# A change to a kernel

A Trainium2 kernel in Tile for eight cores. Each change is traced through the code before it is run; then its result is given, and at the end why.

## The inputs

From the reference program:

~~~python
D_MODEL = 2048
BATCH = 1
SEQ = 256
DEPTH = 1
HEAD_DIM = 128
A_GROUPS = 4
A_WIDTH = A_GROUPS * HEAD_DIM
CHUNK = 128
B_HEADS = 4
DILATED_PAIRS = ((128, 1), (512, 4), (2048, 16))
C_HEADS = 8
C_KV_HEADS = 2
C_GROUP = C_HEADS // C_KV_HEADS
CMP_LEN = 32
CMP_STRIDE = 16
SEL_LEN = 64
SEL_TOP = 16
WIN_LEN = 512
NSA_QBLOCK = 64
BAND_BLOCK = 128
MIX_WIDTH = A_WIDTH + (B_HEADS + C_HEADS) * HEAD_DIM
IN_SPLITS = (2 * A_WIDTH,
             3 * B_HEADS * HEAD_DIM,
             C_HEADS * HEAD_DIM,
             2 * C_KV_HEADS * HEAD_DIM,
             2 * C_KV_HEADS * HEAD_DIM,
             2 * C_KV_HEADS * HEAD_DIM,
             3 * C_HEADS)
IN_WIDTH = sum(IN_SPLITS)
N_MEM = 256
X_HEADS = 4
X_WIDTH = X_HEADS * HEAD_DIM
D_FF = 4 * D_MODEL
EPS = 1e-6
NEG_INF = -1e30
kernel_name = 'hybrid_gmlp_dilated_nsa_decoder'
_drawn_inputs = setup_float32
def setup_float32(seed: int = 0) -> dict:
    key = jax.random.key(0)
    ks = jax.random.split(key, 24)
    f32 = jnp.float32
    def normal(k, shape, scale):
        return jax.random.normal(k, shape, f32) * scale
    def gain(k, shape):
        return 1.0 + normal(k, shape, 0.02)
    L = DEPTH
    return {
        'x': normal(ks[0], (BATCH, SEQ, D_MODEL), 1.0),
        'mem': normal(ks[1], (BATCH, N_MEM, D_MODEL), 1.0),
        'norm_mix': gain(ks[2], (L, D_MODEL)),
        'w_in': normal(ks[3], (L, D_MODEL, IN_WIDTH), D_MODEL ** -0.5),
        'gmlp_ln_g': gain(ks[4], (L, A_WIDTH)),
        'gmlp_ln_b': normal(ks[5], (L, A_WIDTH), 0.02),
        'gmlp_w_s': normal(ks[6], (L, A_GROUPS, CHUNK, CHUNK), CHUNK ** -0.5),
        'gmlp_b_s': gain(ks[7], (L, A_GROUPS, CHUNK)),
        'cmp_pos': normal(ks[8], (L, CMP_LEN, HEAD_DIM), 0.02),
        'cmp_k_w1': normal(ks[9], (L, CMP_LEN * HEAD_DIM, HEAD_DIM), (CMP_LEN * HEAD_DIM) ** -0.5),
        'cmp_k_w2': normal(ks[10], (L, HEAD_DIM, HEAD_DIM), HEAD_DIM ** -0.5),
        'cmp_v_w1': normal(ks[11], (L, CMP_LEN * HEAD_DIM, HEAD_DIM), (CMP_LEN * HEAD_DIM) ** -0.5),
        'cmp_v_w2': normal(ks[12], (L, HEAD_DIM, HEAD_DIM), HEAD_DIM ** -0.5),
        'w_out': normal(ks[13], (L, MIX_WIDTH, D_MODEL), 0.5 * MIX_WIDTH ** -0.5),
        'norm_xattn': gain(ks[14], (L, D_MODEL)),
        'norm_mem': gain(ks[15], (L, D_MODEL)),
        'xattn_wq': normal(ks[16], (L, D_MODEL, X_WIDTH), D_MODEL ** -0.5),
        'xattn_wkv': normal(ks[17], (L, D_MODEL, 2 * X_WIDTH), D_MODEL ** -0.5),
        'xattn_wo': normal(ks[18], (L, X_WIDTH, D_MODEL), 0.5 * X_WIDTH ** -0.5),
        'norm_mlp': gain(ks[19], (L, D_MODEL)),
        'w_up': normal(ks[20], (L, D_MODEL, D_FF), D_MODEL ** -0.5),
        'w_down': normal(ks[21], (L, D_FF, D_MODEL), 0.5 * D_FF ** -0.5),
        'final_norm': gain(ks[22], (D_MODEL,)),
    }
def setup_float32(seed=0):
    import zlib
    import numpy as np
    out = dict(_drawn_inputs(seed))
    spreads = {}
    factors = {'norm_mix': 8.0,
     'gmlp_ln_g': 8.0,
     'gmlp_ln_b': 8.0,
     'gmlp_b_s': 8.0,
     'cmp_pos': 29.976,
     'norm_xattn': 8.0,
     'norm_mem': 8.0,
     'norm_mlp': 17.63,
     'final_norm': 8.076}
    for name, (base, spread) in spreads.items():
        noise = np.random.default_rng([zlib.crc32(name.encode()), seed]).standard_normal(out[name].shape)
        drawn = base * np.exp(spread * noise) if base else spread * noise
        out[name] = jnp.asarray(drawn.astype(out[name].dtype))
    for name, factor in factors.items():
        out[name] = (out[name] * factor).astype(out[name].dtype)
    return out
def setup_inputs():
    return {k: jnp.asarray(v).astype(jnp.bfloat16) for k, v in setup_float32(0).items()}
~~~

## The kernel

This version passes the check below. Parts that the changes do not touch are left out, as marked.

~~~python
import math
from concourse import mybir
import concourse.bass as bass
BF = mybir.dt.bfloat16
FH = mybir.dt.float16
F32 = mybir.dt.float32
I32 = mybir.dt.int32
AF = mybir.ActivationFunctionType
OP = mybir.AluOpType
AX = mybir.AxisListType
G8 = [list(range(8))]
EPS = 1e-6
NEG = -1e30
SC = 128 ** -0.5
def input_shard_spec():
    c = ("core_a", "core_b", "hbm")
    return {
        "mem": (None, "core_a", None),
        "xattn_wkv": (None, None, ("core_b", "hbm")),
        "w_out": (None, None, c),
        "w_up": (None, None, c),
        "w_down": (None, c, None),
# ... lines 23 to 32 left out
def kernel(tc, ins, outs):
    nc = tc.nc
    V, A, P, T, S = nc.vector, nc.scalar, nc.gpsimd, nc.tensor, nc.sync
    out = outs[0]
    def dep(inst, on):
        tc.add_manual_dep(
            inst.ins, on.ins.name,
            mybir.DependencyInfo(mybir.DependencyClass.Sync, mybir.DependencyReason.DATA),
            reason="pace",
        )
    def mm(o, l, r, start, stop, **k):
        return T.matmul(o, lhsT=l, rhs=r, start=start, stop=stop, **k)
    pid = S.partition_id()
    pidv = V.partition_id()
    E = mybir.EngineType
    def bnd(e, lo, hi):
        return nc.s_assert_within(e, lo, hi, skip_runtime_bounds_check_because="a function of the core index, in range for 0..7")
    from contextlib import ExitStack
    with ExitStack() as st:
        cst = st.enter_context(tc.sbuf_pool(name="cst", bufs=1))
        wk = st.enter_context(tc.sbuf_pool(name="wk", bufs=2))
        ps = st.enter_context(tc.psum_pool(name="ps", bufs=2))
# ... lines 55 to 57 left out
        s1p = s1.__enter__()
        def T_(shape, dt, name, pool=None, **k):
            return (pool or cst).tile(shape, dt, name=name, **k)
        def acc(shape, dt=F32, name="acc"):
            return ps.tile(shape, dt, name=name, tag="acc", bufs=4)
        def tp(shape, dt=F32, name="tp"):
            return ps.tile(shape, dt, name=name, tag="tp", bufs=2)
# ... lines 65 to 69 left out
        A.dma_start(out=rows[:], in_=ins["norm_mix"][0].rearrange("(k p) -> k p", p=128))
# ... lines 71 to 93 left out
        idb = T_([128, 128], BF, "idb")
# ... lines 95 to 105 left out
        eps = T_([128, 1], F32, "eps")
# ... lines 107 to 114 left out
        V.tensor_copy(pif[:], pi[:])
        KTall = T_([128, 8, 512], FH, "KTall")
        Nall = T_([128, 8, 256], FH, "Nall")
        Qall = T_([128, 8, 64], FH, "Qall")
        HPall = T_([128, 8, 60], F32, "HPall")
        KVm = T_([128, 8, 256], FH, "KVm")
        mixA = T_([128, 8, 256], FH, "mixA")
        mixC = T_([128, 8, 256], FH, "mixC")
        QP = T_([128, 8, 128], F32, "QP")
        SSr = T_([1, 8, 32], F32, "SSr")
        OA = T_([128, 8, 128], FH, "OA")
        X2R = T_([128, 2, 256], F32, "X2R")
        X2a = [T_([128, 8, 256], BF, f"X2a{i}") for i in range(2)]
        PR = [T_([128, 8, 256], BF, f"PR{i}") for i in range(2)]
        recv = [KTall, Nall, Qall, HPall, KVm, mixA, mixC, QP, SSr, OA, X2R, *X2a, *PR]
        cc = st.enter_context(tc.collective(replica_groups=G8, shared_outs=[t[:] for t in recv], sems=len(recv) + 2))
        nsem = [0]
        def send(dst, src, **pat):
            s = cc.sems[nsem[0]]
            nsem[0] += 1
            inc = cc.remote_dma_broadcast_einops(dst[:], src, remote_sem=s, **pat)
            cc.wait_inc(s, inc, acquire=[dst[:]])
        AG = dict(repeat="R p f -> S p R f")
# ... lines 138 to 140 left out
        bsb = T_([128, 64], BF, "bsb")
# ... lines 142 to 155 left out
        def warm(n, w=512):
            pw = ps.tile([128, 512], F32, name="warm", tag="wm", bufs=1)
            for i in range(n):
                mm(pw[:, 0:w], onb[:], wz[:, 0:w], True, True)
        prt = tp([128, 16], BF, "prt")
        T.transpose(prt[:], rows[:, :], idb[0:16, 0:16])
        warm(6)
        def ln_exp(o, l, i, scale):
            A.activation(l, i, AF.Ln, bias=eps[:], scale=scale)
            A.activation(o, l, AF.Exp, scale=-0.5)
        rsl = T_([128, 8], F32, "rsl")
        ss = T_([128, 8], F32, "ss")
        junk = [T_([128, 1024], BF, f"junk{i}", s1p) for i in range(2)]
        def sq_V(src, col):
            V.scalar_tensor_tensor(junk[0][:, 0:1024], src, 1.0, src, OP.mult, OP.mult, accum_out=ss[:, col:col + 1])
        def sq_A(src, col, n=1024):
            A.activation(junk[1][:, 0:n], src, AF.Square, accum_out=ss[:, col:col + 1])
        def dgm(i, name):
            if True:
                V.tensor_add(ss[:, 2 * i:2 * i + 1], ss[:, 2 * i:2 * i + 1], ss[:, 2 * i + 1:2 * i + 2])
            ln_exp(rsl[:, 2 * i + 1:2 * i + 2], rsl[:, 2 * i:2 * i + 1], ss[:, 2 * i:2 * i + 1], 1.0 / 2048)
            dg = T_([128, 128], FH, name, s1p)
            def rest():
                V.tensor_scalar(dg[:], idf[:], rsl[:, 2 * i + 1:2 * i + 2], None, OP.mult)
            return dg, rest
        def xT(src, dg, q):
            pt = acc([128, 4, 128], name="pt")
            for k in range(4):
                mm(pt[:, k, :], src[:, 512 * q + 128 * k:512 * q + 128 * k + 128], dg[:], True, True)
            return pt
        def ev_V(d, pt, gain, q):
            V.tensor_tensor(d, pt[:], gain[:, 4 * q:4 * q + 4].unsqueeze(2).to_broadcast([128, 4, 128]), OP.mult)
        def ev_A(d, pt, gain, q):
            for k in range(4):
                A.activation(d[:, k, :], pt[:, k, :], AF.Copy, scale=gain[:, 4 * q + k:4 * q + k + 1])
        hT = T_([128, 16, 256], FH, "hT", s1p)
        mT = T_([128, 16, 128], FH, "mT", s1p)
# ... lines 193 to 204 left out
        ktm = T_([128, 2, 256], FH, "ktm")
        pks = [tp([128, 256], name="pk") for b in range(2)]
        def kmm(h, q, first, last):
            for b in range(2):
                for k in range(4 * q, 4 * q + 4):
                    mm(pks[b][:, 128 * h:128 * h + 128], wkt[:, k, 128 * b:128 * b + 128], hT[:, k, 128 * h:128 * h + 128], first and k == 4 * q, last and k == 4 * q + 3)
# ... lines 211 to 226 left out
        for q in (1, 0, 3, 2):
            kmm(1, q, q == 1, q == 2)
        A.copy(ktm[:, 0, :], pks[0][:])
        kev = V.tensor_copy(ktm[:, 1, :], pks[1][:])
        send(KTall, ktm[:].rearrange("p b t -> p (b t)"), **AG)
        xcol = T_([128, 2, 256], BF, "xcol")
        wo_sb = T_([128, 16, 256], BF, "wo_sb")
        w1k = T_([128, 4, 128], BF, "w1k")
        w1v = T_([128, 4, 128], BF, "w1v")
        w2k = T_([128, 128], BF, "w2k")
        w2v = T_([128, 128], BF, "w2v")
        m_sb = T_([128, 2048], BF, "m_sb", s1p, tag="x_sb")
        wkv = T_([128, 16, 256], BF, "wkv", s1p, tag="wkt")
        wq = T_([128, 2, 512], BF, "wq")
        wxo = T_([128, 4, 256], BF, "wxo")
        wup = T_([128, 16, 1024], BF, "wup")
        def load(o, i, after):
            d = S.dma_start(out=o, in_=i)
            dep(d, after)
        def load_up(i, after):
            wu = ins["w_up"][0].rearrange("(r b p) n -> p b r n", p=128, b=2)
            load(wup[:].rearrange("p (r b) n -> p b r n", b=2)[:, i // 4, 2 * (i % 4):2 * (i % 4) + 2, :], wu[:, i // 4, 2 * (i % 4):2 * (i % 4) + 2, :], after)
# ... lines 249 to 256 left out
        cq = T_([128, 2], F32, "cq")
# ... lines 258 to 269 left out
        cntB = T_([128, 256], FH, "cntB")
        V.scalar_tensor_tensor(cntB[:], dsel[:], 0.0, c6[:], OP.is_ge, OP.mult)
        mB = T_([128, 256], BF, "mB")
# ... lines 273 to 278 left out
        rv = T_([128, 1], F32, "rv")
# ... lines 280 to 289 left out
        qtm = T_([128, 8, 2, 2, 16], FH, "qtm")
        for b in range(2):
# ... lines 292 to 297 left out
            for k in range(16):
                mm(pk[:], wqt[:, k, 128 * b:128 * b + 128], hT[:, k, :], k == 0, k == 15)
            src = pk[:].rearrange("p (h s j) -> p s h j", h=2, s=8)
            if b == 0:
                A.activation(qtm[:, :, b, :, :], src, AF.Copy, scale=cq[:, 0:1])
            else:
                qev = V.tensor_scalar(qtm[:, :, b, :, :], src, cq[:, 0:1], None, OP.mult)
        send(Qall, qtm[:].rearrange("p s b h j -> p s (b h j)"), **A2A)
        load(wgt[:], win[:, :, 5120:5144], qev)
        rowsT = T_([128, 32], F32, "rowsT")
        V.tensor_copy(rowsT[:], prt2[:])
        lng, lnb, pos = rowsT[:, 0:4], rowsT[:, 4:8], rowsT[:, 8:12]
        gmem, gxat, gmlp = rowsT[:, 12:28], rowsT[:, 28:30], rowsT[:, 30:32]
        wsT = T_([128, 4, 16], BF, "wsT")
# ... lines 312 to 319 left out
        C0 = 2.0 * math.sqrt(2.0 / math.pi)
        def gelu_sig(xc, xx):
            V.scalar_tensor_tensor(xx, xc, C0 * 0.044715, xc, OP.mult, OP.mult)
            V.scalar_tensor_tensor(xx, xx, C0, xc, OP.add, OP.mult)
            A.activation(xx, xx, AF.Exp, scale=-1.0)
            A.activation(xx, xx, AF.Ln, bias=1.0)
            A.activation(xx, xx, AF.Exp, scale=-1.0)
        nbm = T_([128, 2, 128], FH, "nbm")
        pn = acc([128, 2, 128], name="pn")
        for h in range(2):
            for k in range(16):
                mm(pn[:, h, :], hT[:, k, 128 * h:128 * h + 128], wnb[:, k, :], k == 0, k == 15)
        hp = T_([128, 60], F32, "hp")
        ph = tp([128, 60], name="ph")
        for i in range(2):
            for j in range(4):
                mm(ph[:, 30 * i:30 * i + 30], (w1k, w1v)[i][:, j, :], kcg[:, i, :, :, j].rearrange("p g n -> p (g n)"), j == 0, j == 3)
        nbx = T_([128, 256], F32, "nbx", s1p, tag="u1")
        nbs = T_([128, 256], F32, "nbs", s1p, tag="u2")
        pnf = pn[:].rearrange("p h n -> p (h n)")
        V.tensor_scalar(nbx[:], pnf, -7.5, None, OP.max)
        V.scalar_tensor_tensor(nbs[:], nbx[:], C0 * 0.044715, nbx[:], OP.mult, OP.mult)
        V.scalar_tensor_tensor(nbs[:], nbs[:], C0, nbx[:], OP.add, OP.mult)
        hev = V.tensor_copy(hp[:], ph[:])
        send(HPall, hp[:], **AG)
        A.activation(nbs[:], nbs[:], AF.Exp, scale=-1.0)
        A.activation(nbs[:], nbs[:], AF.Ln, bias=1.0)
        A.activation(nbs[:], nbs[:], AF.Exp, scale=-1.0)
        nev = V.scalar_tensor_tensor(nbm[:].rearrange("p h n -> p (h n)"), nbs[:], cq[:, 1:2], pnf, OP.max, OP.mult)
        send(Nall, nbm[:].rearrange("p b t -> p (b t)"), **AG)
        vT = T_([128, 2, 2, 2, 128], FH, "vT")
        pvt = tp([128, 8, 128], FH, "pvt")
        for i in range(2):
            for g in range(2):
                for h in range(2):
                    T.transpose(pvt[:, 4 * i + 2 * g + h, :], KTall[:, 5 + 2 * i, 256 * g + 128 * h:256 * g + 128 * h + 128], idh[:])
        Qs = Qall[:, 2:8, :].rearrange("p r (b t) -> p (r b) t", b=2)
        qg = [Qall[:, 4 + 2 * g:6 + 2 * g, :].rearrange("p r t -> p (r t)") for g in range(2)]
        sc = []
        for g in range(2):
            pS = acc([128, 2, 256], name="pS")
            for i in range(2):
                mm(pS[:, i, :], qg[g], KTall[:, 4 + 2 * i, 256 * g:256 * g + 256], True, False)
                mm(pS[:, i, :], idb[:], mC[:], False, True)
            sc.append(pS)
        pSd = acc([128, 256], name="pSd")
        for h in range(4):
            mm(pSd[32 * h:32 * h + 32, :], Qs[:, h, :], KTall[:, h // 2, 256 * (h % 2):256 * (h % 2) + 256], True, False, tile_position=(0, 32 * h))
            mm(pSd[32 * h:32 * h + 32, :], idb[:, 32 * h:32 * h + 32], mB[:], False, True, tile_position=(0, 32 * h))
        pg = tp([128, 2, 3], name="pg")
        for h in range(4):
            for k in range(16):
                mm(pg[32 * h:32 * h + 32, :, :], hO[:, k, :],
                   wgt[:, k, :].rearrange("p (g r b) -> p g r b", g=2, r=4)[:, :, h, :],
                   k == 0, k == 15, tile_position=(0, 32 * h))
        pw1 = tp([128, 64], name="pw1")
        mm(pw1[:], onb[:], wsT[:].rearrange("p g t -> p (g t)"), True, True)
        nm = T_([128, 8], F32, "nm")
        den = T_([128, 8], F32, "den")
        wgh = T_([128, 8], F32, "wgh")
        pb_ = [T_([128, 2, 256], FH, f"pb{g}") for g in range(3)]
        V.tensor_reduce(nm[:, 4:5], pSd[:], AX.X, OP.max, negate=True)
        A.activation(pb_[2][:, 0, :], pSd[:], AF.Exp, bias=nm[:, 4:5])
        load(m_sb[:], ins["mem"][0], nev)
        load(w2k[:], ins["cmp_k_w2"][0], nev)
        load(w2v[:], ins["cmp_v_w2"][0], nev)
        load(wkv[:], ins["xattn_wkv"][0].rearrange("(k p) n -> p k n", p=128), nev)
        load(xcol[:], ins["x"][0].rearrange("(h p) n -> p h n", p=128)[:, :, bass.ds(pid * 256, 256)], hev)
        for i in range(2):
            load(wo_sb[:, 8 * i:8 * i + 8, :], ins["w_out"][0].rearrange("(k p) n -> p k n", p=128)[:, 8 * i:8 * i + 8, :], hev)
        load(wq[:], ins["xattn_wq"][0].rearrange("(k p) n -> p k n", p=128), hev)
        load(wxo[:], ins["xattn_wo"][0].rearrange("(k p) n -> p k n", p=128), hev)
        for g in range(2):
            V.tensor_reduce(nm[:, 2 * g:2 * g + 2], sc[g][:], AX.X, OP.max, negate=True)
            for i in range(2):
                A.activation(pb_[g][:, i, :], sc[g][:, i, :], AF.Exp, bias=nm[:, 2 * g + i:2 * g + i + 1], accum_out=den[:, 2 * g + i:2 * g + i + 1])
            if g == 0:
                V.scalar_tensor_tensor(pb_[2][:, 1, :], pb_[2][:, 0, :], 1.0, cntB[:], OP.mult, OP.mult, accum_out=den[:, 4:5])
        A.copy(vT[:].rearrange("p a b c d -> p (a b c d)"), pvt[:].rearrange("p a b -> p (a b)"))
        sq_V(m_sb[:, 0:1024], 4)
        V.reciprocal(wgh[:, 4:5], den[:, 4:5])
        V.tensor_scalar(pb_[2][:, 1, :], pb_[2][:, 1, :], wgh[:, 4:5], None, OP.mult)
        ptd = tp([128, 2, 128], FH, "ptd")
        for i in range(2):
            T.transpose(ptd[:, i, :], pb_[2][:, 1, 128 * i:128 * i + 128], idh[:])
        pTd = T_([128, 2, 128], FH, "pTd")
        gt = T_([128, 6], F32, "gt")
        V.tensor_scalar(gt[:], pg[:].rearrange("p g b -> p (g b)"), -40.0, None, OP.max)
        A.activation(gt[:], gt[:], AF.Exp, scale=-1.0)
        A.activation(gt[:], gt[:], AF.Ln, bias=1.0)
        A.activation(gt[:], gt[:], AF.Exp, scale=-1.0)
        A.copy(pTd[:], ptd[:])
        ux = Qall[:, 0:2, :]
        uc = T_([128, 2, 64], F32, "uc")
        ug = T_([128, 2, 64], F32, "ug")
        V.tensor_scalar(uc[:], ux, -7.5, None, OP.max)
        V.reciprocal(wgh[:, 0:4], den[:, 0:4])
        gelu_sig(uc[:], ug[:])
        V.tensor_tensor(wgh[:, 0:4].rearrange("p (g i) -> p g i", g=2), wgh[:, 0:4].rearrange("p (g i) -> p g i", g=2), gt[:].rearrange("p (g i) -> p g i", g=2)[:, :, 1:3], OP.mult)
        pO2 = ps.tile([128, 256], F32, name="pO2", tag="po", bufs=1)
        mm(pO2[:], zb[:], wz[:, 0:256], True, False, skip_group_check=True)
        pOs = [pO2[:, 0:128], pO2[:, 128:256]]
        for g in range(2):
            pt = tp([128, 4, 128], FH, "ptt")
            for i in range(2):
                V.tensor_scalar(pb_[g][:, i, :], pb_[g][:, i, :], wgh[:, 2 * g + i:2 * g + i + 1], None, OP.mult)
                for h in range(2):
                    T.transpose(pt[:, 2 * i + h, :], pb_[g][:, i, 128 * h:128 * h + 128], idh[:])
            pT = T_([128, 4, 128], FH, f"pT{g}")
            A.copy(pT[:], pt[:])
            pO = pOs[g]
            for i in range(2):
                for h in range(2):
                    mm(pO, vT[:, i, g, h, :], pT[:, 2 * i + h, :], False, False, skip_group_check=True)
            if g == 0:
                sq_A(m_sb[:, 1024:2048], 5)
        gz = gt[:].rearrange("p (g i) -> p g i", g=2)[:, :, 0]
        V.tensor_scalar(gz, gz, rv[:], None, OP.mult)
        V.tensor_tensor(ug[:], ug[:], ux, OP.mult)
        bia = T_([128, 4, 16], F32, "bia")
        for g in range(4):
            V.scalar_tensor_tensor(bia[:, g, :], pw1[:, 16 * g:16 * g + 16], lnb[:, g:g + 1], bsb[:, 16 * g:16 * g + 16], OP.mult, OP.add)
        u4 = ug[:].rearrange("p r (b c t) -> p (r b) c t", b=2, c=2)
        ua = T_([128, 4, 2, 16], F32, "ua")
        ub = T_([128, 4, 2, 16], F32, "ub")
        V.tensor_tensor(ua[:].rearrange("p g c t -> p g (c t)"), ug[:].rearrange("p r (b x) -> p (r b) x", b=2), lng.unsqueeze(2).to_broadcast([128, 4, 32]), OP.mult)
        V.tensor_tensor(ub[:], u4, bia[:].unsqueeze(2).to_broadcast([128, 4, 2, 16]), OP.mult)
        mix = T_([128, 16, 32], FH, "mix")
        pOd = acc([128, 128], name="pOd")
        for h in range(4):
            for i in range(2):
                mm(pOd[:, 32 * h:32 * h + 32], Nall[:, 4 + h, 128 * i:128 * i + 128], pTd[:, i, 32 * h:32 * h + 32], i == 0, i == 1)
        A.copy(mix[:, 4:8, :].rearrange("p a b -> p (a b)"), pOd[:])
        vh = T_([128, 2, 512], FH, "vh", s1p)
        st6 = T_([128, 2, 4, 6], F32, "st6")
        mv = T_([128, 2, 2], F32, "mv")
        vl = T_([128, 4], F32, "vl")
        vin = [Nall[:, 0:4, 128 * c:128 * c + 128] for c in range(2)]
        hs = T_([128, 60], F32, "hs")
        h2 = T_([128, 60], F32, "h2")
        h3 = T_([128, 60], F32, "h3")
        def bn(c, gs):
            for g in gs:
                V.bn_stats(st6[:, c, g, :], vin[c][:, g, :])
            if gs[-1] == 3:
                V.bn_aggr(mv[:, c, :], st6[:, c, :, :])
        def vnorm(c):
            V.tensor_scalar(vh[:, c, :].rearrange("p (g f) -> p g f", g=4), vin[c], mv[:, c, 0:1], vl[:, 2 * c + 1:2 * c + 2], OP.subtract, OP.mult)
        V.tensor_reduce(hs[:], HPall[:].rearrange("p r f -> p f r"), AX.X, OP.add)
        bn(0, [0])
        V.tensor_scalar(h3[:], hs[:], -7.5, None, OP.max)
        bn(0, [1])
        V.scalar_tensor_tensor(h2[:], h3[:], C0 * 0.044715, h3[:], OP.mult, OP.mult)
        bn(0, [2])
        V.scalar_tensor_tensor(h2[:], h2[:], C0, h3[:], OP.add, OP.mult)
        A.activation(h2[:], h2[:], AF.Exp, scale=-1.0)
        A.activation(h2[:], h2[:], AF.Ln, bias=1.0)
        A.activation(h2[:], h2[:], AF.Exp, scale=-1.0)
        bn(0, [3])
        ln_exp(vl[:, 1:2], vl[:, 0:1], mv[:, 0, 1:2], 1.0)
        bn(1, [0, 1, 2, 3])
        ln_exp(vl[:, 3:4], vl[:, 2:3], mv[:, 1, 1:2], 1.0)
        hk = T_([128, 60], FH, "hk")
        V.tensor_tensor(hk[:], h2[:], hs[:], OP.mult)
        vnorm(0)
        vnorm(1)
        pkc = tp([128, 30], name="pkc")
        mm(pkc[:], w2k[:], hk[:, 0:30], True, True)
        pvc = tp([15, 2, 128], name="pvc")
        for g in range(2):
            mm(pvc[:, g, :], hk[:, 30 + 15 * g:45 + 15 * g], w2v[:], True, True)
        kc = T_([128, 30], FH, "kc")
        V.tensor_copy(kc[:], pkc[:])
        vc = T_([15, 2, 128], FH, "vc")
        A.copy(vc[:], pvc[:])
        psv = acc([128, 4, 2, 16], name="psv")
        for c in range(2):
            for g in range(4):
                mm(psv[:, g, c, :], vh[:, c, 128 * g:128 * g + 128], wsT[:, g, :], True, True)
        mTq = lambda q: mT[:, 4 * q:4 * q + 4, :]
        pSc = acc([128, 2, 15], name="pSc")
        for g in range(2):
            mm(pSc[:, g, :], qg[g], kc[:, 15 * g:15 * g + 15], True, False)
            mm(pSc[:, g, :], idb[:], mK[:], False, True)
        V.tensor_tensor(ua[:], psv[:], ua[:], OP.mult)
        V.tensor_reduce(nm[:, 6:8], pSc[:], AX.X, OP.max, negate=True)
        pc_ = T_([128, 2, 15], FH, "pc_")
        for g in range(2):
            A.activation(pc_[:, g, :], pSc[:, g, :], AF.Exp, bias=nm[:, 6 + g:7 + g], accum_out=den[:, 6 + g:7 + g])
        V.tensor_tensor(mix[:, 0:4, :].rearrange("p a b -> p (a b)").bitcast(BF), ua[:].rearrange("p g c t -> p (g c t)"), ub[:].rearrange("p g c t -> p (g c t)"), OP.add)
        send(mixA, mix[:, 0:8, :].rearrange("p a b -> p (a b)"), **AG)
        V.reciprocal(wgh[:, 6:8], den[:, 6:8])
        V.tensor_tensor(wgh[:, 6:8], wgh[:, 6:8], gz, OP.mult)
        V.tensor_tensor(pc_[:], pc_[:], wgh[:, 6:8].unsqueeze(2).to_broadcast([128, 2, 15]), OP.mult)
        warm(2)
        ptc = tp([15, 2, 128], FH, "ptc")
        for g in range(2):
            T.transpose(ptc[:, g, :], pc_[:, g, :], idh[:])
        pcT = T_([15, 2, 128], FH, "pcT")
        V.tensor_copy(pcT[:], ptc[:])
        for g in range(2):
            mm(pOs[g], vc[:, g, :], pcT[:, g, :], False, True, skip_group_check=True)
        V.tensor_copy(mix[:, 8:12, :].rearrange("p a b -> p (a b)"), pOs[0])
        mev = A.copy(mix[:, 12:16, :].rearrange("p a b -> p (a b)"), pOs[1])
        send(mixC, mix[:, 8:16, :].rearrange("p a b -> p (a b)"), **AG)
        for i in range(3):
            load_up(i, mev)
        dgM, drM = dgm(2, "dgM")
        drM()
        pm = [xT(m_sb[:], dgM, q) for q in range(2)]
        ev_V(mTq(0), pm[0], gmem, 0)
        ev_A(mTq(1), pm[1], gmem, 1)
        pm += [xT(m_sb[:], dgM, q) for q in range(2, 4)]
        ev_V(mTq(2), pm[2], gmem, 2)
        ev_A(mTq(3), pm[3], gmem, 3)
# ... lines 535 to 537 left out
        pxs = []
        def proj(b, fs):
            for f in fs:
                src = (mixA if f < 8 else mixC)[:, :, 32 * (f % 8):32 * (f % 8) + 32]
                if f < 4:
                    src = src.bitcast(BF)
                mm(pxs[b][:].rearrange("p r h j -> p r (h j)"), wo_sb[:, f, 128 * b:128 * b + 128], src, False, f == 15, skip_group_check=True)
        for b in range(2):
            pxs.append(acc([128, 8, 2, 16], name="px"))
            for h in range(2):
                mm(pxs[b][:, :, h, :], xcol[:, h, 128 * b:128 * b + 128], idb[:].rearrange("p (r j) -> p r j", r=8), h == 0, False, skip_group_check=True)
            proj(b, range(8))
        def kvproj(b):
            pk = acc([128, 128], name="pkv")
            for k in range(16):
                mm(pk[:], wkv[:, k, 128 * b:128 * b + 128], mT[:, k, :], k == 0, k == 15)
            return pk
        kvm = T_([128, 2, 128], FH, "kvm")
        V.tensor_copy(kvm[:, 0, :], kvproj(0)[:])
        A.copy(kvm[:, 1, :], kvproj(1)[:])
        send(KVm, kvm[:].rearrange("p b t -> p (b t)"), **AG)
        for b in range(2):
            proj(b, range(8, 16))
            pxf = pxs[b][:].rearrange("p r h j -> p (r h j)")
            V.tensor_scalar(x1g[:, b, :], pxf, gxat[:, b:b + 1], None, OP.mult)
            A.activation(sq[:, b, :], pxf, AF.Square)
# ... lines 564 to 576 left out
        A.copy(ssm[:].rearrange("p r t -> p (r t)"), pss[:])
        send(SSr, ssm[:], **A2A)
        x1gf = T_([128, 2, 256], F32, "x1gf")
        for b in range(2):
# ... lines 581 to 617 left out
        pOx = ps.tile([128, 128], F32, name="pOx", tag="po", bufs=1)
# ... lines 619 to 644 left out
        wdn = late.tile([128, 8, 2048], BF, name="wdn")
        for i in range(8):
            load(wdn[:, i:i + 1, :], ins["w_down"][0].rearrange("(k p) n -> p k n", p=128)[:, i:i + 1, :], x2ev)
        hid = late.tile([128, 8, 2, 128], BF, name="hid")
        pus = {}
        def up(f, b):
            if b == 0:
                pus[f] = acc([128, 8, 2, 16], name="pu")
            for r in range(8):
                mm(pus[f][:].rearrange("p r h j -> p (r h j)"), wup[:, 2 * r + b, 128 * f:128 * f + 128], X2a[b][:, r, :], b == 0 and r == 0, b == 1 and r == 7)
        def act(f):
            rl = wk.tile([128, 8, 2, 16], F32, name="rl", tag="rl")
            A.activation(rl[:], pus[f][:], AF.Relu)
            V.tensor_tensor(hid[:, f, :, :].rearrange("p h (r j) -> p r h j", r=8), rl[:], rl[:], OP.mult)
        for f in range(4):
            up(f, 0)
        x2t = late.tile([128, 2, 256], F32, name="x2t")
# ... lines 662 to 682 left out
        gf = late.tile([128, 256], F32, name="gf")
# ... lines 684 to 692 left out
        part = late.tile([128, 2, 2048], BF, name="part")
        YA = [t[:].bitcast(BF) for t in (mixA, mixC)]
        def down(h, c):
            pd = acc([128, 512], name="pd")
            for k in range(8):
                mm(pd[:], hid[:, k, h, :], wdn[:, k, 512 * c:512 * c + 512], k == 0, k == 7)
            (A.copy if c % 2 == 0 else V.tensor_copy)(part[:, h, 512 * c:512 * c + 512], pd[:])
# ... lines 700 to 716 left out
        def ship(h):
            send(PR[h], part[:, h, :], rearrange="R (S p) (f n) -> S (p f) R n", sizes=dict(p=16, f=8))
# ... lines 719 to 727 left out
~~~

## The check

Each version is built for the chip and then run in the instruction-level simulator with its race detector on. The run must end, and the outputs must be finite and agree with the reference within bounds. A version can fail by a data race, a semaphore race, a deadlock, NaN or inf, wrong values, a read of memory that it has not written, or a refusal by the build. The simulator fills memory that was never written with NaN and refuses most reads of bytes that still belong to an earlier tile. Tile gives a tile its slot at its first write; tiles of one tag take their slots in the order in which the code first writes them, while other ready work may be reordered; a deadlock over slots is found when the kernel is built.

## Change 1, to the kernel above

~~~diff
--- before.py
+++ after.py
@@ -114,7 +114,7 @@
         pif = T_([128, 1], F32, "pif")
         V.tensor_copy(pif[:], pi[:])
         KTall = T_([128, 8, 512], FH, "KTall")
-        Nall = T_([128, 8, 256], FH, "Nall")
+        Nall = T_([128, 8, 280], FH, "Nall")
         Qall = T_([128, 8, 64], FH, "Qall")
         HPall = T_([128, 8, 60], F32, "HPall")
         KVm = T_([128, 8, 256], FH, "KVm")
@@ -227,7 +227,7 @@
         for q in (1, 0, 3, 2):
             kmm(1, q, q == 1, q == 2)
         A.copy(ktm[:, 0, :], pks[0][:])
-        kev = V.tensor_copy(ktm[:, 1, :], pks[1][:])
+        kev = A.copy(ktm[:, 1, :], pks[1][:])
         send(KTall, ktm[:].rearrange("p b t -> p (b t)"), **AG)
         xcol = T_([128, 2, 256], BF, "xcol")
         wo_sb = T_([128, 16, 256], BF, "wo_sb")
@@ -298,12 +298,11 @@
             for k in range(16):
                 mm(pk[:], wqt[:, k, 128 * b:128 * b + 128], hT[:, k, :], k == 0, k == 15)
             src = pk[:].rearrange("p (h s j) -> p s h j", h=2, s=8)
-            if b == 0:
-                A.activation(qtm[:, :, b, :, :], src, AF.Copy, scale=cq[:, 0:1])
-            else:
-                qev = V.tensor_scalar(qtm[:, :, b, :, :], src, cq[:, 0:1], None, OP.mult)
+            qev = A.activation(qtm[:, :, b, :, :], src, AF.Copy, scale=cq[:, 0:1])
         send(Qall, qtm[:].rearrange("p s b h j -> p s (b h j)"), **A2A)
         load(wgt[:], win[:, :, 5120:5144], qev)
+        load(w2k[:], ins["cmp_k_w2"][0], qev)
+        load(w2v[:], ins["cmp_v_w2"][0], qev)
         rowsT = T_([128, 32], F32, "rowsT")
         V.tensor_copy(rowsT[:], prt2[:])
         lng, lnb, pos = rowsT[:, 0:4], rowsT[:, 4:8], rowsT[:, 8:12]
@@ -324,7 +323,7 @@
             A.activation(xx, xx, AF.Exp, scale=-1.0)
             A.activation(xx, xx, AF.Ln, bias=1.0)
             A.activation(xx, xx, AF.Exp, scale=-1.0)
-        nbm = T_([128, 2, 128], FH, "nbm")
+        nbm = T_([128, 280], FH, "nbm")
         pn = acc([128, 2, 128], name="pn")
         for h in range(2):
             for k in range(16):
@@ -334,19 +333,14 @@
         for i in range(2):
             for j in range(4):
                 mm(ph[:, 30 * i:30 * i + 30], (w1k, w1v)[i][:, j, :], kcg[:, i, :, :, j].rearrange("p g n -> p (g n)"), j == 0, j == 3)
+        hev = A.copy(hp[:], ph[:])
+        send(HPall, hp[:], **AG)
+        load(xcol[:], ins["x"][0].rearrange("(h p) n -> p h n", p=128)[:, :, bass.ds(pid * 256, 256)], hev)
         nbx = T_([128, 256], F32, "nbx", s1p, tag="u1")
         nbs = T_([128, 256], F32, "nbs", s1p, tag="u2")
         pnf = pn[:].rearrange("p h n -> p (h n)")
         V.tensor_scalar(nbx[:], pnf, -7.5, None, OP.max)
-        V.scalar_tensor_tensor(nbs[:], nbx[:], C0 * 0.044715, nbx[:], OP.mult, OP.mult)
-        V.scalar_tensor_tensor(nbs[:], nbs[:], C0, nbx[:], OP.add, OP.mult)
-        hev = V.tensor_copy(hp[:], ph[:])
-        send(HPall, hp[:], **AG)
-        A.activation(nbs[:], nbs[:], AF.Exp, scale=-1.0)
-        A.activation(nbs[:], nbs[:], AF.Ln, bias=1.0)
-        A.activation(nbs[:], nbs[:], AF.Exp, scale=-1.0)
-        nev = V.scalar_tensor_tensor(nbm[:].rearrange("p h n -> p (h n)"), nbs[:], cq[:, 1:2], pnf, OP.max, OP.mult)
-        send(Nall, nbm[:].rearrange("p b t -> p (b t)"), **AG)
+        gelu_sig(nbx[:], nbs[:])
         vT = T_([128, 2, 2, 2, 128], FH, "vT")
         pvt = tp([128, 8, 128], FH, "pvt")
         for i in range(2):
@@ -355,6 +349,10 @@
                     T.transpose(pvt[:, 4 * i + 2 * g + h, :], KTall[:, 5 + 2 * i, 256 * g + 128 * h:256 * g + 128 * h + 128], idh[:])
         Qs = Qall[:, 2:8, :].rearrange("p r (b t) -> p (r b) t", b=2)
         qg = [Qall[:, 4 + 2 * g:6 + 2 * g, :].rearrange("p r t -> p (r t)") for g in range(2)]
+        pSd = acc([128, 256], name="pSd")
+        for h in range(4):
+            mm(pSd[32 * h:32 * h + 32, :], Qs[:, h, :], KTall[:, h // 2, 256 * (h % 2):256 * (h % 2) + 256], True, False, tile_position=(0, 32 * h))
+            mm(pSd[32 * h:32 * h + 32, :], idb[:, 32 * h:32 * h + 32], mB[:], False, True, tile_position=(0, 32 * h))
         sc = []
         for g in range(2):
             pS = acc([128, 2, 256], name="pS")
@@ -362,156 +360,115 @@
                 mm(pS[:, i, :], qg[g], KTall[:, 4 + 2 * i, 256 * g:256 * g + 256], True, False)
                 mm(pS[:, i, :], idb[:], mC[:], False, True)
             sc.append(pS)
-        pSd = acc([128, 256], name="pSd")
-        for h in range(4):
-            mm(pSd[32 * h:32 * h + 32, :], Qs[:, h, :], KTall[:, h // 2, 256 * (h % 2):256 * (h % 2) + 256], True, False, tile_position=(0, 32 * h))
-            mm(pSd[32 * h:32 * h + 32, :], idb[:, 32 * h:32 * h + 32], mB[:], False, True, tile_position=(0, 32 * h))
         pg = tp([128, 2, 3], name="pg")
         for h in range(4):
             for k in range(16):
                 mm(pg[32 * h:32 * h + 32, :, :], hO[:, k, :],
                    wgt[:, k, :].rearrange("p (g r b) -> p g r b", g=2, r=4)[:, :, h, :],
                    k == 0, k == 15, tile_position=(0, 32 * h))
-        pw1 = tp([128, 64], name="pw1")
+        pw1 = ps.tile([128, 64], F32, name="pw1", tag="wm", bufs=1)
         mm(pw1[:], onb[:], wsT[:].rearrange("p g t -> p (g t)"), True, True)
         nm = T_([128, 8], F32, "nm")
         den = T_([128, 8], F32, "den")
         wgh = T_([128, 8], F32, "wgh")
+        gt = T_([128, 6], F32, "gt")
         pb_ = [T_([128, 2, 256], FH, f"pb{g}") for g in range(3)]
         V.tensor_reduce(nm[:, 4:5], pSd[:], AX.X, OP.max, negate=True)
         A.activation(pb_[2][:, 0, :], pSd[:], AF.Exp, bias=nm[:, 4:5])
+        nev = V.scalar_tensor_tensor(nbm[:, 0:256], nbs[:], cq[:, 1:2], pnf, OP.max, OP.mult)
+        V.tensor_reduce(nm[:, 0:2], sc[0][:], AX.X, OP.max, negate=True)
+        nst = nbm[:, 256:280].bitcast(F32)
+        for c in range(2):
+            V.bn_stats(nst[:, 6 * c:6 * c + 6], nbm[:, 128 * c:128 * c + 128])
+        send(Nall, nbm[:], **AG)
+        for i in range(2):
+            load(wo_sb[:, 8 * i:8 * i + 8, :], ins["w_out"][0].rearrange("(k p) n -> p k n", p=128)[:, 8 * i:8 * i + 8, :], nev)
         load(m_sb[:], ins["mem"][0], nev)
-        load(w2k[:], ins["cmp_k_w2"][0], nev)
-        load(w2v[:], ins["cmp_v_w2"][0], nev)
-        load(wkv[:], ins["xattn_wkv"][0].rearrange("(k p) n -> p k n", p=128), nev)
-        load(xcol[:], ins["x"][0].rearrange("(h p) n -> p h n", p=128)[:, :, bass.ds(pid * 256, 256)], hev)
-        for i in range(2):
-            load(wo_sb[:, 8 * i:8 * i + 8, :], ins["w_out"][0].rearrange("(k p) n -> p k n", p=128)[:, 8 * i:8 * i + 8, :], hev)
-        load(wq[:], ins["xattn_wq"][0].rearrange("(k p) n -> p k n", p=128), hev)
-        load(wxo[:], ins["xattn_wo"][0].rearrange("(k p) n -> p k n", p=128), hev)
-        for g in range(2):
-            V.tensor_reduce(nm[:, 2 * g:2 * g + 2], sc[g][:], AX.X, OP.max, negate=True)
+        load(wq[:], ins["xattn_wq"][0].rearrange("(k p) n -> p k n", p=128), nev)
+        load(wxo[:], ins["xattn_wo"][0].rearrange("(k p) n -> p k n", p=128), nev)
+        def exps(g):
             for i in range(2):
                 A.activation(pb_[g][:, i, :], sc[g][:, i, :], AF.Exp, bias=nm[:, 2 * g + i:2 * g + i + 1], accum_out=den[:, 2 * g + i:2 * g + i + 1])
-            if g == 0:
-                V.scalar_tensor_tensor(pb_[2][:, 1, :], pb_[2][:, 0, :], 1.0, cntB[:], OP.mult, OP.mult, accum_out=den[:, 4:5])
+        exps(0)
+        V.tensor_scalar(gt[:], pg[:].rearrange("p g b -> p (g b)"), -40.0, None, OP.max)
+        V.tensor_reduce(nm[:, 2:4], sc[1][:], AX.X, OP.max, negate=True)
+        hs = T_([128, 60], F32, "hs")
+        h2 = T_([128, 60], F32, "h2")
+        h3 = T_([128, 60], F32, "h3")
+        V.tensor_reduce(hs[:], HPall[:].rearrange("p r f -> p f r"), AX.X, OP.add)
         A.copy(vT[:].rearrange("p a b c d -> p (a b c d)"), pvt[:].rearrange("p a b -> p (a b)"))
-        sq_V(m_sb[:, 0:1024], 4)
+        V.tensor_scalar(h3[:], hs[:], -7.5, None, OP.max)
+        V.scalar_tensor_tensor(pb_[2][:, 1, :], pb_[2][:, 0, :], 1.0, cntB[:], OP.mult, OP.mult, accum_out=den[:, 4:5])
+        V.scalar_tensor_tensor(h2[:], h3[:], C0 * 0.044715, h3[:], OP.mult, OP.mult)
         V.reciprocal(wgh[:, 4:5], den[:, 4:5])
+        V.scalar_tensor_tensor(h2[:], h2[:], C0, h3[:], OP.add, OP.mult)
         V.tensor_scalar(pb_[2][:, 1, :], pb_[2][:, 1, :], wgh[:, 4:5], None, OP.mult)
+        exps(1)
+        A.activation(gt[:], gt[:], AF.Exp, scale=-1.0)
+        A.activation(h2[:], h2[:], AF.Exp, scale=-1.0)
+        A.activation(gt[:], gt[:], AF.Ln, bias=1.0)
+        A.activation(h2[:], h2[:], AF.Ln, bias=1.0)
+        A.activation(gt[:], gt[:], AF.Exp, scale=-1.0)
+        A.activation(h2[:], h2[:], AF.Exp, scale=-1.0)
         ptd = tp([128, 2, 128], FH, "ptd")
         for i in range(2):
             T.transpose(ptd[:, i, :], pb_[2][:, 1, 128 * i:128 * i + 128], idh[:])
         pTd = T_([128, 2, 128], FH, "pTd")
-        gt = T_([128, 6], F32, "gt")
-        V.tensor_scalar(gt[:], pg[:].rearrange("p g b -> p (g b)"), -40.0, None, OP.max)
-        A.activation(gt[:], gt[:], AF.Exp, scale=-1.0)
-        A.activation(gt[:], gt[:], AF.Ln, bias=1.0)
-        A.activation(gt[:], gt[:], AF.Exp, scale=-1.0)
         A.copy(pTd[:], ptd[:])
-        ux = Qall[:, 0:2, :]
-        uc = T_([128, 2, 64], F32, "uc")
-        ug = T_([128, 2, 64], F32, "ug")
-        V.tensor_scalar(uc[:], ux, -7.5, None, OP.max)
         V.reciprocal(wgh[:, 0:4], den[:, 0:4])
-        gelu_sig(uc[:], ug[:])
         V.tensor_tensor(wgh[:, 0:4].rearrange("p (g i) -> p g i", g=2), wgh[:, 0:4].rearrange("p (g i) -> p g i", g=2), gt[:].rearrange("p (g i) -> p g i", g=2)[:, :, 1:3], OP.mult)
+        gz = gt[:].rearrange("p (g i) -> p g i", g=2)[:, :, 0]
+        V.tensor_scalar(gz, gz, rv[:], None, OP.mult)
+        hk = T_([128, 60], FH, "hk")
+        for i in range(2):
+            V.tensor_scalar(pb_[0][:, i, :], pb_[0][:, i, :], wgh[:, i:i + 1], None, OP.mult)
+        V.tensor_tensor(hk[:], h2[:], hs[:], OP.mult)
+        for i in range(2):
+            V.tensor_scalar(pb_[1][:, i, :], pb_[1][:, i, :], wgh[:, 2 + i:3 + i], None, OP.mult)
         pO2 = ps.tile([128, 256], F32, name="pO2", tag="po", bufs=1)
         mm(pO2[:], zb[:], wz[:, 0:256], True, False, skip_group_check=True)
         pOs = [pO2[:, 0:128], pO2[:, 128:256]]
-        for g in range(2):
+        pts = []
+        pTs = [T_([128, 4, 128], FH, f"pT{g}") for g in range(2)]
+        def ptrans(g):
             pt = tp([128, 4, 128], FH, "ptt")
             for i in range(2):
-                V.tensor_scalar(pb_[g][:, i, :], pb_[g][:, i, :], wgh[:, 2 * g + i:2 * g + i + 1], None, OP.mult)
                 for h in range(2):
                     T.transpose(pt[:, 2 * i + h, :], pb_[g][:, i, 128 * h:128 * h + 128], idh[:])
-            pT = T_([128, 4, 128], FH, f"pT{g}")
-            A.copy(pT[:], pt[:])
-            pO = pOs[g]
+            A.copy(pTs[g][:], pt[:])
+        def pvmm(g):
             for i in range(2):
                 for h in range(2):
-                    mm(pO, vT[:, i, g, h, :], pT[:, 2 * i + h, :], False, False, skip_group_check=True)
-            if g == 0:
-                sq_A(m_sb[:, 1024:2048], 5)
-        gz = gt[:].rearrange("p (g i) -> p g i", g=2)[:, :, 0]
-        V.tensor_scalar(gz, gz, rv[:], None, OP.mult)
-        V.tensor_tensor(ug[:], ug[:], ux, OP.mult)
-        bia = T_([128, 4, 16], F32, "bia")
-        for g in range(4):
-            V.scalar_tensor_tensor(bia[:, g, :], pw1[:, 16 * g:16 * g + 16], lnb[:, g:g + 1], bsb[:, 16 * g:16 * g + 16], OP.mult, OP.add)
-        u4 = ug[:].rearrange("p r (b c t) -> p (r b) c t", b=2, c=2)
-        ua = T_([128, 4, 2, 16], F32, "ua")
-        ub = T_([128, 4, 2, 16], F32, "ub")
-        V.tensor_tensor(ua[:].rearrange("p g c t -> p g (c t)"), ug[:].rearrange("p r (b x) -> p (r b) x", b=2), lng.unsqueeze(2).to_broadcast([128, 4, 32]), OP.mult)
-        V.tensor_tensor(ub[:], u4, bia[:].unsqueeze(2).to_broadcast([128, 4, 2, 16]), OP.mult)
-        mix = T_([128, 16, 32], FH, "mix")
-        pOd = acc([128, 128], name="pOd")
-        for h in range(4):
-            for i in range(2):
-                mm(pOd[:, 32 * h:32 * h + 32], Nall[:, 4 + h, 128 * i:128 * i + 128], pTd[:, i, 32 * h:32 * h + 32], i == 0, i == 1)
-        A.copy(mix[:, 4:8, :].rearrange("p a b -> p (a b)"), pOd[:])
-        vh = T_([128, 2, 512], FH, "vh", s1p)
-        st6 = T_([128, 2, 4, 6], F32, "st6")
-        mv = T_([128, 2, 2], F32, "mv")
-        vl = T_([128, 4], F32, "vl")
-        vin = [Nall[:, 0:4, 128 * c:128 * c + 128] for c in range(2)]
-        hs = T_([128, 60], F32, "hs")
-        h2 = T_([128, 60], F32, "h2")
-        h3 = T_([128, 60], F32, "h3")
-        def bn(c, gs):
-            for g in gs:
-                V.bn_stats(st6[:, c, g, :], vin[c][:, g, :])
-            if gs[-1] == 3:
-                V.bn_aggr(mv[:, c, :], st6[:, c, :, :])
-        def vnorm(c):
-            V.tensor_scalar(vh[:, c, :].rearrange("p (g f) -> p g f", g=4), vin[c], mv[:, c, 0:1], vl[:, 2 * c + 1:2 * c + 2], OP.subtract, OP.mult)
-        V.tensor_reduce(hs[:], HPall[:].rearrange("p r f -> p f r"), AX.X, OP.add)
-        bn(0, [0])
-        V.tensor_scalar(h3[:], hs[:], -7.5, None, OP.max)
-        bn(0, [1])
-        V.scalar_tensor_tensor(h2[:], h3[:], C0 * 0.044715, h3[:], OP.mult, OP.mult)
-        bn(0, [2])
-        V.scalar_tensor_tensor(h2[:], h2[:], C0, h3[:], OP.add, OP.mult)
-        A.activation(h2[:], h2[:], AF.Exp, scale=-1.0)
-        A.activation(h2[:], h2[:], AF.Ln, bias=1.0)
-        A.activation(h2[:], h2[:], AF.Exp, scale=-1.0)
-        bn(0, [3])
-        ln_exp(vl[:, 1:2], vl[:, 0:1], mv[:, 0, 1:2], 1.0)
-        bn(1, [0, 1, 2, 3])
-        ln_exp(vl[:, 3:4], vl[:, 2:3], mv[:, 1, 1:2], 1.0)
-        hk = T_([128, 60], FH, "hk")
-        V.tensor_tensor(hk[:], h2[:], hs[:], OP.mult)
-        vnorm(0)
-        vnorm(1)
-        pkc = tp([128, 30], name="pkc")
+                    mm(pOs[g], vT[:, i, g, h, :], pTs[g][:, 2 * i + h, :], False, False, skip_group_check=True)
+        ptrans(0)
+        pkc = acc([128, 30], name="pkc")
         mm(pkc[:], w2k[:], hk[:, 0:30], True, True)
-        pvc = tp([15, 2, 128], name="pvc")
+        pvc = acc([15, 2, 128], name="pvc")
         for g in range(2):
             mm(pvc[:, g, :], hk[:, 30 + 15 * g:45 + 15 * g], w2v[:], True, True)
         kc = T_([128, 30], FH, "kc")
         V.tensor_copy(kc[:], pkc[:])
         vc = T_([15, 2, 128], FH, "vc")
+        ptrans(1)
         A.copy(vc[:], pvc[:])
-        psv = acc([128, 4, 2, 16], name="psv")
-        for c in range(2):
-            for g in range(4):
-                mm(psv[:, g, c, :], vh[:, c, 128 * g:128 * g + 128], wsT[:, g, :], True, True)
-        mTq = lambda q: mT[:, 4 * q:4 * q + 4, :]
         pSc = acc([128, 2, 15], name="pSc")
         for g in range(2):
             mm(pSc[:, g, :], qg[g], kc[:, 15 * g:15 * g + 15], True, False)
             mm(pSc[:, g, :], idb[:], mK[:], False, True)
-        V.tensor_tensor(ua[:], psv[:], ua[:], OP.mult)
         V.tensor_reduce(nm[:, 6:8], pSc[:], AX.X, OP.max, negate=True)
         pc_ = T_([128, 2, 15], FH, "pc_")
         for g in range(2):
             A.activation(pc_[:, g, :], pSc[:, g, :], AF.Exp, bias=nm[:, 6 + g:7 + g], accum_out=den[:, 6 + g:7 + g])
-        V.tensor_tensor(mix[:, 0:4, :].rearrange("p a b -> p (a b)").bitcast(BF), ua[:].rearrange("p g c t -> p (g c t)"), ub[:].rearrange("p g c t -> p (g c t)"), OP.add)
-        send(mixA, mix[:, 0:8, :].rearrange("p a b -> p (a b)"), **AG)
+        pvmm(0)
+        pvmm(1)
+        ux = Qall[:, 0:2, :]
+        uc = T_([128, 2, 64], F32, "uc")
+        ug = T_([128, 2, 64], F32, "ug")
+        V.tensor_scalar(uc[:], ux, -7.5, None, OP.max)
+        gelu_sig(uc[:], ug[:])
         V.reciprocal(wgh[:, 6:8], den[:, 6:8])
         V.tensor_tensor(wgh[:, 6:8], wgh[:, 6:8], gz, OP.mult)
         V.tensor_tensor(pc_[:], pc_[:], wgh[:, 6:8].unsqueeze(2).to_broadcast([128, 2, 15]), OP.mult)
-        warm(2)
         ptc = tp([15, 2, 128], FH, "ptc")
         for g in range(2):
             T.transpose(ptc[:, g, :], pc_[:, g, :], idh[:])
@@ -519,19 +476,48 @@
         V.tensor_copy(pcT[:], ptc[:])
         for g in range(2):
             mm(pOs[g], vc[:, g, :], pcT[:, g, :], False, True, skip_group_check=True)
+        mix = T_([128, 16, 32], FH, "mix")
         V.tensor_copy(mix[:, 8:12, :].rearrange("p a b -> p (a b)"), pOs[0])
         mev = A.copy(mix[:, 12:16, :].rearrange("p a b -> p (a b)"), pOs[1])
         send(mixC, mix[:, 8:16, :].rearrange("p a b -> p (a b)"), **AG)
+        load(wkv[:], ins["xattn_wkv"][0].rearrange("(k p) n -> p k n", p=128), mev)
+        pOd = acc([128, 128], name="pOd")
+        for h in range(4):
+            for i in range(2):
+                mm(pOd[:, 32 * h:32 * h + 32], Nall[:, 4 + h, 128 * i:128 * i + 128], pTd[:, i, 32 * h:32 * h + 32], i == 0, i == 1)
+        A.copy(mix[:, 4:8, :].rearrange("p a b -> p (a b)"), pOd[:])
+        vh = T_([128, 2, 512], FH, "vh", s1p)
+        mv = T_([128, 2, 2], F32, "mv")
+        vl = T_([128, 4], F32, "vl")
+        for c in range(2):
+            V.bn_aggr(mv[:, c, :], Nall[:, 0:4, 256:280].bitcast(F32)[:, :, 6 * c:6 * c + 6])
+        A.activation(vl[:, 0:2], mv[:, :, 1], AF.Ln, bias=eps[:])
+        A.activation(vl[:, 2:4], vl[:, 0:2], AF.Exp, scale=-0.5)
+        V.tensor_tensor(ug[:], ug[:], ux, OP.mult)
+        bia = T_([128, 4, 16], F32, "bia")
+        for g in range(4):
+            V.scalar_tensor_tensor(bia[:, g, :], pw1[:, 16 * g:16 * g + 16], lnb[:, g:g + 1], bsb[:, 16 * g:16 * g + 16], OP.mult, OP.add)
+        for c in range(2):
+            V.tensor_scalar(vh[:, c, :].rearrange("p (g f) -> p g f", g=4), Nall[:, 0:4, 128 * c:128 * c + 128], mv[:, c, 0:1], vl[:, 2 + c:3 + c], OP.subtract, OP.mult)
+        u4 = ug[:].rearrange("p r (b c t) -> p (r b) c t", b=2, c=2)
+        ua = T_([128, 4, 2, 16], F32, "ua")
+        ub = T_([128, 4, 2, 16], F32, "ub")
+        V.tensor_tensor(ua[:].rearrange("p g c t -> p g (c t)"), ug[:].rearrange("p r (b x) -> p (r b) x", b=2), lng.unsqueeze(2).to_broadcast([128, 4, 32]), OP.mult)
+        V.tensor_tensor(ub[:], u4, bia[:].unsqueeze(2).to_broadcast([128, 4, 2, 16]), OP.mult)
+        psv = acc([128, 4, 2, 16], name="psv")
+        for c in range(2):
+            for g in range(4):
+                mm(psv[:, g, c, :], vh[:, c, 128 * g:128 * g + 128], wsT[:, g, :], True, True)
+        V.tensor_tensor(ua[:], psv[:], ua[:], OP.mult)
+        aev = V.tensor_tensor(mix[:, 0:4, :].rearrange("p a b -> p (a b)").bitcast(BF), ua[:].rearrange("p g c t -> p (g c t)"), ub[:].rearrange("p g c t -> p (g c t)"), OP.add)
+        send(mixA, mix[:, 0:8, :].rearrange("p a b -> p (a b)"), **AG)
         for i in range(3):
-            load_up(i, mev)
+            load_up(i, aev)
+        mTq = lambda q: mT[:, 4 * q:4 * q + 4, :]
+        sq_A(m_sb[:, 0:1024], 4)
+        sq_V(m_sb[:, 1024:2048], 5)
         dgM, drM = dgm(2, "dgM")
         drM()
-        pm = [xT(m_sb[:], dgM, q) for q in range(2)]
-        ev_V(mTq(0), pm[0], gmem, 0)
-        ev_A(mTq(1), pm[1], gmem, 1)
-        pm += [xT(m_sb[:], dgM, q) for q in range(2, 4)]
-        ev_V(mTq(2), pm[2], gmem, 2)
-        ev_A(mTq(3), pm[3], gmem, 3)
         x1m = T_([128, 2, 256], F32, "x1m")
         x1g = T_([128, 2, 256], BF, "x1g")
         sq = T_([128, 2, 256], BF, "sq")
@@ -541,23 +527,19 @@
                 src = (mixA if f < 8 else mixC)[:, :, 32 * (f % 8):32 * (f % 8) + 32]
                 if f < 4:
                     src = src.bitcast(BF)
-                mm(pxs[b][:].rearrange("p r h j -> p r (h j)"), wo_sb[:, f, 128 * b:128 * b + 128], src, False, f == 15, skip_group_check=True)
+                mm(pxs[b][:].rearrange("p r h j -> p r (h j)"), wo_sb[:, f, 128 * b:128 * b + 128], src, False, f == 7, skip_group_check=True)
         for b in range(2):
             pxs.append(acc([128, 8, 2, 16], name="px"))
             for h in range(2):
                 mm(pxs[b][:, :, h, :], xcol[:, h, 128 * b:128 * b + 128], idb[:].rearrange("p (r j) -> p r j", r=8), h == 0, False, skip_group_check=True)
+            proj(b, range(8, 16))
+        for q in range(4):
+            pm = tp([128, 4, 128], name="pm")
+            for k in range(4):
+                mm(pm[:, k, :], m_sb[:, 512 * q + 128 * k:512 * q + 128 * k + 128], dgM[:], True, True)
+            (ev_A if q % 2 else ev_V)(mTq(q), pm, gmem, q)
+        for b in range(2):
             proj(b, range(8))
-        def kvproj(b):
-            pk = acc([128, 128], name="pkv")
-            for k in range(16):
-                mm(pk[:], wkv[:, k, 128 * b:128 * b + 128], mT[:, k, :], k == 0, k == 15)
-            return pk
-        kvm = T_([128, 2, 128], FH, "kvm")
-        V.tensor_copy(kvm[:, 0, :], kvproj(0)[:])
-        A.copy(kvm[:, 1, :], kvproj(1)[:])
-        send(KVm, kvm[:].rearrange("p b t -> p (b t)"), **AG)
-        for b in range(2):
-            proj(b, range(8, 16))
             pxf = pxs[b][:].rearrange("p r h j -> p (r h j)")
             V.tensor_scalar(x1g[:, b, :], pxf, gxat[:, b:b + 1], None, OP.mult)
             A.activation(sq[:, b, :], pxf, AF.Square)
@@ -576,6 +558,15 @@
         ssm = T_([1, 8, 32], F32, "ssm")
         A.copy(ssm[:].rearrange("p r t -> p (r t)"), pss[:])
         send(SSr, ssm[:], **A2A)
+        def kvproj(b):
+            pk = acc([128, 128], name="pkv")
+            for k in range(16):
+                mm(pk[:], wkv[:, k, 128 * b:128 * b + 128], mT[:, k, :], k == 0, k == 15)
+            return pk
+        kvm = T_([128, 2, 128], FH, "kvm")
+        V.tensor_copy(kvm[:, 0, :], kvproj(0)[:])
+        A.copy(kvm[:, 1, :], kvproj(1)[:])
+        send(KVm, kvm[:].rearrange("p b t -> p (b t)"), **AG)
         x1gf = T_([128, 2, 256], F32, "x1gf")
         for b in range(2):
             pxf = pxs[b][:].rearrange("p r h j -> p (r h j)")
~~~

### Trace

1. The hunks in order.
 - `Nall` becomes `[128, 8, 280]`.
 - `kev` moves to ScalarE.
 - Both `qtm` evacuations go to ScalarE. The `w2k`/`w2v` loads are paced on `qev`.
 - `nbm` becomes `[128, 280]`. `hev` and the `HPall` send move earlier, `xcol` follows them, and `gelu_sig` replaces the inline sigmoid.
 - `pSd` is written before `sc`. `pw1` takes tag `wm`.
 - LayerNorm statistics travel in `nbm[:, 256:280]`.
 - The compressed-attention work is interleaved, `pkc`/`pvc` use `acc`, and `mixC` is sent before `mixA`.
 - `pm` uses `tp`, `proj` order is reversed, and `kvproj` and the `KVm` send come after `SSr`.

2. Statistics layout. 24 fp16 elements are 48 bytes, or 12 fp32. `nst[:, 6 * c:6 * c + 6]` for c=0 covers 0:6 and for c=1 covers 6:12, so all 280 elements of `nbm` are written before `send(Nall, nbm[:], **AG)`. The byte offset in `nbm` is 512. In `Nall`, core r's statistics start at 560r + 512: 512, 1072, 1632, 2192, all multiples of 4. The fp32 row step is 140, so `bitcast(F32)[:, :, 6 * c:6 * c + 6]` is `[128, 4, 6]`, the shape that `st6[:, c, :, :]` had.

3. Do the statistics mean the same thing? The old code ran `bn_stats` on `Nall[:, g, 128c:128c+128]`, which is core g's `nbm`. The new code runs it on that core before sending, over the same fp16 values. `bn_aggr` then merges four groups. `vl` is now `[ln0, ln1, r0, r1]`, and `vl[:, 2 + c:3 + c]` reads r0 and r1. The values agree.

4. The fp32 bits travel under an fp16 name. Low halves of means can look like fp16 NaN. Source and destination are both FH, so the transfer is a copy with no cast, and only F32 views read columns 256:280. The arithmetic readers use `128 * c:128 * c + 128` and `128 * i:128 * i + 128`, below 256. No printed arithmetic sees those patterns as fp16. Whether the simulator tests transferred halves for finiteness is not printed, so some risk stays.

5. Does anything read `nbm` or `pn` too early? `nev` reads `nbs` after the last `Exp` in `gelu_sig`, with the same formula as the removed lines. `bn_stats` reads what `nev` wrote on the same engine, where a semaphore is still needed. Tile tracks that RAW dependency through the tile.

6. `acc`, four slots. First writes run `pn`, `pSd`, `sc[0]`, `sc[1]`, filling all four. `pkc` needs `pn`, freed by `nev`. `pvc` needs `pSd`, freed by the `pb_[2]` exponent. `pSc` needs `sc[0]`, freed by `exps(0)`, and `pOd` needs `sc[1]`, freed by `exps(1)`. `psv` takes `pkc`'s slot after `kc`. The two `px` take slots after `vc` and the `pc_` exponents, and stay held. `pkv` twice fits in the slots of `pOd` and `psv`. None of those releases needs the later tile, so there is no cycle.

7. `tp`, two slots. `ph` is freed by `hev`, `pvt` by the `vT` copy, `pg` by the `gt` max, `ptd` by the `pTd` copy, and then come two `ptt`, `ptc` and four `pm`. `ptt` for g=1 needs `ptd` gone; `A.copy(pTd[:], ptd[:])` precedes it on ScalarE. Each `pm` is 4 x 128 fp32 = 2048 bytes, one bank, evacuated in its own trip. The chain moves forward.

8. `wm` holds one bank. `pw1` follows `warm(6)`, is read by the four `bia` instructions, and `warm(2)` is removed. `bia` depends on `pw1`, `lnb` and `bsb` only, so a later user of the bank can wait for it safely.

9. `pO2`: the zero matmul with start `True` covers 256 columns; `pvmm(0)`, `pvmm(1)` and the `pcT` matmuls use start `False`. No second start clears the bank. `pxs[b]` has one start at h=0; h=1 finds clear bits and overwrites, as the Trainium skill says for a matmul without first_mm. Blocks f=8..15 then 0..7 add, and `stop` at f==7 is the last. The sum over 16 blocks is complete.

10. New names and moved reads. `w2k` and `w2v` have one load each, the later ones being removed. `hs`, `h2`, `h3`, `hk`, `gz`, `ux` are all written before use. `gt` is allocated before its max; its third activation precedes the `wgh` product and `gz`. `mTq` is defined before the `pm` loop. `ss` columns 4 and 5 still receive the two halves of `m_sb`, with engines swapped, and `junk` is 1024 wide. Operands are legal: `nev`, `gt` and the `ua` product each have one PSUM input on VectorE; no GpSimd instruction touches PSUM.

11. Queue waits on SyncE. `wkv` waits on `mev`, then `load_up` on `aev`. Does `aev` need anything behind `wkv`? It needs `psv`, `ub`, `mix`, with no later load. `m_sb`, `wq`, `wxo`, `wo_sb` and `xcol` are issued before `wkv`. The `x_sb` and `wkt` predecessors are last used in the projections of `hT`. Closed by that order.

12. Sends. The count stays the same, one semaphore each through `nsem`, and every core runs the same order. Swapping `mixA`/`mixC` and `KVm`/`SSr` renumbers them alike everywhere. `mix[:, 0:8, :]` is written while `mix[:, 8:16, :]` may be in flight: disjoint bytes, and waiting would not cycle.

13. `kvproj` now reads `wkv` and `mT`, both from `s1p`, after `SSr`. The line that closes `s1` is left out, so nothing is held against this. Space grows by 384 bytes for `Nall` and 48 for `nbm`, less 192 for `st6`.

14. Weighing: no cycle, unwritten read or wrong index follows from the printed lines. The riskiest new access is the fp32 view of `Nall[:, 0:4, 256:280]`. It is closed by `nst` filling those 24 elements before the send and by the 4-byte alignment of every row. The residual doubts are transfer of fp16-looking NaN bits and the unseen end of `s1p`. The forecast is a pass.

Verdict before the run: it passes the check (chance of passing: 75 in 100).

### Result

The version produced NaN or inf.

~~~text
concourse.bass_interp.WorkerFailure: Worker process crashed during simulation: 1 (exit code 1), 2 (exit code 1), 3 (exit code 1), 4 (exit code 1), 5 (exit code 1), 6 (exit code 1), 7 (exit code 1), 8 (exit code 1)
Worker 1 raised bass_rust.NonfiniteError: nbm_460 has 18 nan elements, 0.05022321428571428%
(The other workers' errors are in this exception's `raised`, and on stderr.)
~~~

## Why change 1 failed

Another version passed the same check. Against the failing version:

~~~diff
--- before.py
+++ after.py
@@ -114,7 +114,8 @@
         pif = T_([128, 1], F32, "pif")
         V.tensor_copy(pif[:], pi[:])
         KTall = T_([128, 8, 512], FH, "KTall")
-        Nall = T_([128, 8, 280], FH, "Nall")
+        Nall32 = T_([128, 8, 140], F32, "Nall")
+        Nall = Nall32[:].bitcast(FH)
         Qall = T_([128, 8, 64], FH, "Qall")
         HPall = T_([128, 8, 60], F32, "HPall")
         KVm = T_([128, 8, 256], FH, "KVm")
@@ -126,7 +127,7 @@
         X2R = T_([128, 2, 256], F32, "X2R")
         X2a = [T_([128, 8, 256], BF, f"X2a{i}") for i in range(2)]
         PR = [T_([128, 8, 256], BF, f"PR{i}") for i in range(2)]
-        recv = [KTall, Nall, Qall, HPall, KVm, mixA, mixC, QP, SSr, OA, X2R, *X2a, *PR]
+        recv = [KTall, Nall32, Qall, HPall, KVm, mixA, mixC, QP, SSr, OA, X2R, *X2a, *PR]
         cc = st.enter_context(tc.collective(replica_groups=G8, shared_outs=[t[:] for t in recv], sems=len(recv) + 2))
         nsem = [0]
         def send(dst, src, **pat):
@@ -323,7 +324,8 @@
             A.activation(xx, xx, AF.Exp, scale=-1.0)
             A.activation(xx, xx, AF.Ln, bias=1.0)
             A.activation(xx, xx, AF.Exp, scale=-1.0)
-        nbm = T_([128, 280], FH, "nbm")
+        nbm32 = T_([128, 140], F32, "nbm")
+        nbm = nbm32[:].bitcast(FH)
         pn = acc([128, 2, 128], name="pn")
         for h in range(2):
             for k in range(16):
@@ -377,10 +379,10 @@
         A.activation(pb_[2][:, 0, :], pSd[:], AF.Exp, bias=nm[:, 4:5])
         nev = V.scalar_tensor_tensor(nbm[:, 0:256], nbs[:], cq[:, 1:2], pnf, OP.max, OP.mult)
         V.tensor_reduce(nm[:, 0:2], sc[0][:], AX.X, OP.max, negate=True)
-        nst = nbm[:, 256:280].bitcast(F32)
+        nst = nbm32[:, 128:140]
         for c in range(2):
             V.bn_stats(nst[:, 6 * c:6 * c + 6], nbm[:, 128 * c:128 * c + 128])
-        send(Nall, nbm[:], **AG)
+        send(Nall32, nbm32[:], **AG)
         for i in range(2):
             load(wo_sb[:, 8 * i:8 * i + 8, :], ins["w_out"][0].rearrange("(k p) n -> p k n", p=128)[:, 8 * i:8 * i + 8, :], nev)
         load(m_sb[:], ins["mem"][0], nev)
@@ -490,7 +492,7 @@
         mv = T_([128, 2, 2], F32, "mv")
         vl = T_([128, 4], F32, "vl")
         for c in range(2):
-            V.bn_aggr(mv[:, c, :], Nall[:, 0:4, 256:280].bitcast(F32)[:, :, 6 * c:6 * c + 6])
+            V.bn_aggr(mv[:, c, :], Nall32[:, 0:4, 128 + 6 * c:134 + 6 * c])
         A.activation(vl[:, 0:2], mv[:, :, 1], AF.Ln, bias=eps[:])
         A.activation(vl[:, 2:4], vl[:, 0:2], AF.Exp, scale=-0.5)
         V.tensor_tensor(ug[:], ug[:], ux, OP.mult)
~~~

The message names `nbm`: 18 NaN elements, 0.0502232%. 18 / (128 x 280) = 18 / 35840 gives exactly that, so the whole tile was counted in its declared type, `nbm = T_([128, 280], FH, "nbm")`.

Columns 256:280 are not fp16 numbers. `nst = nbm[:, 256:280].bitcast(F32)` lets `V.bn_stats` store 12 fp32 values per partition there. The low 16 bits of an fp32 value are arbitrary mantissa bits; when bits 10 to 14 are all ones and bits 0 to 9 not all zero, they spell an fp16 NaN. High halves would need an fp32 exponent of at least 248, which these statistics cannot have. The NaNs are thus likely low halves. Whether a `bn_stats` or the send tripped the test is not named.

The repair declares `nbm32` and `Nall32` as F32 and takes fp16 by bitcast. Bytes and arithmetic are unchanged, and finite fp16 pairs never form an fp32 NaN, so it silences the check.

The printed arithmetic readers use columns 256:280 only as F32, and the skill page on DMA reserves casts for differing source and destination types. On a chip these bytes would be copied and read back unchanged; only the checker objects (not run there).

The trace in hindsight. Step 4 went wrong. It saw the mechanism, "Low halves of means can look like fp16 NaN", then played it down with "No printed arithmetic sees those patterns as fp16" and left open only a test of the transferred halves. That gave weight to arithmetic readers alone. The check lists "NaN or inf" as a failure beside "wrong values", the message counts NaN in `nbm`, which is not an output, and `nbm` is declared FH. `send(Nall, nbm[:], **AG)` also reads all 280 columns as fp16.

An estimate was available: about 1 low half in 32 is a NaN pattern, over 128 x 12 = 1536 fp32 values, less any whose low bits are all zero. Some hits were near certain, so "some risk stays" was too mild and step 14 should have led with it. Step 2 proved only layout and alignment.

Step 11 is loose: it gives the `x_sb` and `wkt` predecessors one last use, the projections of `hT`. `wkt` is read in `kmm`; the `x_sb` predecessor's uses are not in printed lines. The other recounted numbers stand: 384, 48 and 192 bytes, and the `acc` rotation as far as its tiles are printed.

To carry over. When fp32 words are packed by bitcast into a tile declared fp16, ask whether the simulator's finiteness test will read their low halves in the declared type. Declaring the tile F32 and viewing the finite fp16 part by bitcast avoids it.
